# Softmax normalization of the layer-1 memory step moved from VectorE to GpSimd, with the GpSimd query and key copies reordered around it

A Trainium2 kernel in raw Bass, reviewed for correctness before it was run.

## The reference

~~~python
import math
import jax, jax.numpy as jnp
from jax import lax
import numpy as np
D_MODEL = 1024
BATCH = 1
SEQ = 512
DEPTH = 2
HEAD_DIM = 64
N_GROUPS = D_MODEL // HEAD_DIM
N_MEM_HEADS = 4
N_MIX_HEADS = N_GROUPS - N_MEM_HEADS
D_MIX = N_MIX_HEADS * HEAD_DIM
D_MEM = N_MEM_HEADS * HEAD_DIM
CHUNK = 128
Q_BLOCK = 128
N_MEM_TOKENS = 256
D_FF = 4 * D_MODEL
N_A_LAYERS = DEPTH - DEPTH // 2
N_B_LAYERS = DEPTH // 2
DN_ALPHA = (2 * DEPTH) ** 0.25
DN_BETA = (8 * DEPTH) ** -0.25
LN_EPS = 1e-5
kernel_name = "yoco_gmlp_fox_memory_hybrid"
def layer_norm(x, g, b):
    xf = x.astype(jnp.float32)
    mu = jnp.mean(xf, axis=-1, keepdims=True)
    var = jnp.mean(jnp.square(xf - mu), axis=-1, keepdims=True)
    y = (xf - mu) * lax.rsqrt(var + LN_EPS)
    return (y * g.astype(jnp.float32) + b.astype(jnp.float32)).astype(x.dtype)
def chunked_sgu(u, v, w_s, b_s):
    bsz, s, g, dh = v.shape
    n_chunks = s // CHUNK
    causal = jnp.tril(jnp.ones((CHUNK, CHUNK), dtype=bool))
    w = jnp.where(causal[None], w_s, jnp.zeros_like(w_s))
    vc = v.reshape(bsz, n_chunks, CHUNK, g, dh)
    mixed = jnp.einsum('gts,bnsgd->bntgd', w, vc) + b_s.T[None, None, :, :, None]
    return u * mixed.reshape(bsz, s, g, dh)
def fox_attention(q, k, v, logcum):
    bsz, s, h, dh = q.shape
    n_blk = s // Q_BLOCK
    scale = 1.0 / math.sqrt(dh)
    qb = q.reshape(bsz, n_blk, Q_BLOCK, h, dh).transpose(1, 0, 2, 3, 4)
    cb = logcum.reshape(bsz, h, n_blk, Q_BLOCK).transpose(2, 0, 1, 3)
    kpos = jnp.arange(s)
    def one_block(args):
        qi, ci, i = args
        sc = jnp.einsum('bqhd,bkhd->bhqk', qi, k).astype(jnp.float32) * scale
        sc = sc + ci[..., None] - logcum[:, :, None, :]
        qpos = i * Q_BLOCK + jnp.arange(Q_BLOCK)
        mask = kpos[None, :] <= qpos[:, None]
        sc = jnp.where(mask[None, None], sc, -jnp.inf)
        p = jax.nn.softmax(sc, axis=-1)
        return jnp.einsum('bhqk,bkhd->bqhd', p.astype(v.dtype), v)
    out = lax.map(one_block, (qb, cb, jnp.arange(n_blk)))
    return out.transpose(1, 0, 2, 3, 4).reshape(bsz, s, h, dh)
def memory_attention(qm, mk, mv):
    scale = 1.0 / math.sqrt(qm.shape[-1])
    sc = jnp.einsum('bshd,bmhd->bhsm', qm, mk).astype(jnp.float32) * scale
    p = jax.nn.softmax(sc, axis=-1)
    out = jnp.einsum('bhsm,bmhd->bshd', p.astype(mv.dtype), mv)
    return out.reshape(qm.shape[0], qm.shape[1], D_MEM)
def sq_relu_mlp(x, w_up, w_down):
    h = jnp.square(jax.nn.relu(x @ w_up))
    return h @ w_down
def setup_inputs(seed: int = 0) -> dict:
    key = jax.random.key(seed)
    ks = jax.random.split(key, 20)
    f32 = jnp.float32
    d = D_MODEL
    nrm = lambda k, shp: jax.random.normal(k, shp, f32)
    x = nrm(ks[0], (BATCH, SEQ, d))
    mem = nrm(ks[1], (BATCH, N_MEM_TOKENS, d))
    a_w_in = nrm(ks[2], (N_A_LAYERS, d, 2 * D_MIX + D_MEM)) * d ** -0.5
    a_sgu_ln_g = 1.0 + 0.02 * nrm(ks[3], (N_A_LAYERS, D_MIX))
    a_sgu_ln_b = 0.02 * nrm(ks[4], (N_A_LAYERS, D_MIX))
    a_w_s = nrm(ks[5], (N_A_LAYERS, N_MIX_HEADS, CHUNK, CHUNK)) * (0.5 * CHUNK ** -0.5)
    a_b_s = 1.0 + 0.02 * nrm(ks[6], (N_A_LAYERS, N_MIX_HEADS, CHUNK))
    kv_wk = nrm(ks[7], (d, D_MIX)) * d ** -0.5
    kv_wv = nrm(ks[8], (d, D_MIX)) * d ** -0.5 * DN_BETA
    kv_wf = nrm(ks[9], (d, N_MIX_HEADS)) * d ** -0.5
    kv_w = jnp.concatenate([kv_wk, kv_wv, kv_wf], axis=-1)
    kv_b_f = jnp.linspace(1.0, 6.0, N_MIX_HEADS, dtype=f32) + 0.01 * nrm(ks[10], (N_MIX_HEADS,))
    b_w_q = nrm(ks[11], (N_B_LAYERS, d, D_MIX + D_MEM)) * d ** -0.5
    mk = nrm(ks[12], (DEPTH, d, D_MEM)) * d ** -0.5
    mv = nrm(ks[13], (DEPTH, d, D_MEM)) * d ** -0.5 * DN_BETA
    mem_w_kv = jnp.concatenate([mk, mv], axis=-1)
    w_o = nrm(ks[14], (DEPTH, D_MIX + D_MEM, d)) * (D_MIX + D_MEM) ** -0.5 * DN_BETA
    ln_g = 1.0 + 0.02 * nrm(ks[15], (DEPTH, 2, d))
    ln_b = 0.02 * nrm(ks[16], (DEPTH, 2, d))
    w_up = nrm(ks[17], (DEPTH, d, D_FF)) * d ** -0.5
    w_down = nrm(ks[18], (DEPTH, D_FF, d)) * D_FF ** -0.5 * DN_BETA
    return {"x": x, "mem": mem, "a_w_in": a_w_in, "a_sgu_ln_g": a_sgu_ln_g,
            "a_sgu_ln_b": a_sgu_ln_b, "a_w_s": a_w_s, "a_b_s": a_b_s,
            "kv_w": kv_w, "kv_b_f": kv_b_f, "b_w_q": b_w_q, "mem_w_kv": mem_w_kv,
            "w_o": w_o, "ln_g": ln_g, "ln_b": ln_b, "w_up": w_up, "w_down": w_down}
def reference(x, mem, a_w_in, a_sgu_ln_g, a_sgu_ln_b, a_w_s, a_b_s, kv_w, kv_b_f,
              b_w_q, mem_w_kv, w_o, ln_g, ln_b, w_up, w_down):
    bsz, s, _ = x.shape
    m = mem.shape[1]
    k_sh = v_sh = logcum = None
    for layer in range(DEPTH):
        if layer < N_A_LAYERS:
            z = x @ a_w_in[layer]
            zu = jax.nn.gelu(z[..., :D_MIX])
            zv = layer_norm(jax.nn.gelu(z[..., D_MIX:2 * D_MIX]), a_sgu_ln_g[layer], a_sgu_ln_b[layer])
            qm = z[..., 2 * D_MIX:]
            mix = chunked_sgu(zu.reshape(bsz, s, N_MIX_HEADS, HEAD_DIM),
                              zv.reshape(bsz, s, N_MIX_HEADS, HEAD_DIM),
                              a_w_s[layer], a_b_s[layer]).reshape(bsz, s, D_MIX)
        else:
            if layer == N_A_LAYERS:
                kvf = x @ kv_w
                k_sh = kvf[..., :D_MIX].reshape(bsz, s, N_MIX_HEADS, HEAD_DIM)
                v_sh = kvf[..., D_MIX:2 * D_MIX].reshape(bsz, s, N_MIX_HEADS, HEAD_DIM)
                f_logit = kvf[..., 2 * D_MIX:].astype(jnp.float32) + kv_b_f.astype(jnp.float32)
                logcum = jnp.cumsum(jax.nn.log_sigmoid(f_logit), axis=1).transpose(0, 2, 1)
            j = layer - N_A_LAYERS
            z = x @ b_w_q[j]
            q = z[..., :D_MIX].reshape(bsz, s, N_MIX_HEADS, HEAD_DIM)
            qm = z[..., D_MIX:]
            mix = fox_attention(q, k_sh, v_sh, logcum).reshape(bsz, s, D_MIX)
        mkv = mem @ mem_w_kv[layer]
        mk = mkv[..., :D_MEM].reshape(bsz, m, N_MEM_HEADS, HEAD_DIM)
        mv = mkv[..., D_MEM:].reshape(bsz, m, N_MEM_HEADS, HEAD_DIM)
        mo = memory_attention(qm.reshape(bsz, s, N_MEM_HEADS, HEAD_DIM), mk, mv)
        y = jnp.concatenate([mix, mo], axis=-1) @ w_o[layer]
        x = layer_norm(DN_ALPHA * x + y, ln_g[layer, 0], ln_b[layer, 0])
        x = layer_norm(DN_ALPHA * x + sq_relu_mlp(x, w_up[layer], w_down[layer]),
                       ln_g[layer, 1], ln_b[layer, 1])
    return x
_drawn_inputs = setup_inputs
def setup_inputs(seed=0):
    import zlib
    import numpy as np
    out = dict(_drawn_inputs(seed))
    spreads = {}
    factors = {'mem': 4.469, 'a_sgu_ln_g': 28.711, 'a_sgu_ln_b': 29.714, 'a_b_s': 8.0, 'mem_w_kv': 3.627}
    for name, (base, spread) in spreads.items():
        noise = np.random.default_rng([zlib.crc32(name.encode()), seed]).standard_normal(out[name].shape)
        drawn = base * np.exp(spread * noise) if base else spread * noise
        out[name] = __import__('jax').numpy.asarray(drawn.astype(out[name].dtype))
    for name, factor in factors.items():
        out[name] = (out[name] * factor).astype(out[name].dtype)
    return out
~~~

## The kernel before

This version passed the check below.

Parts that the change does not touch are left out, as marked.

~~~python
from contextlib import ExitStack
import concourse.bass as bass
from concourse import mybir
from concourse.alu_op_type import AluOpType as ALU
ACT = mybir.ActivationFunctionType
AX = mybir.AxisListType
F32 = mybir.dt.float32
F32R = mybir.dt.float32r
P = 128
HALF = P // 2
MASKED = -1.0e37
LN_EPS = 1e-5
class Pos:
    def __init__(self, base, trip=None, step=0):
        self.base, self.trip, self.step = base, trip, step
    def at(self, off=0, mul=1):
        n = self.base * mul + off
        return n if self.trip is None else self.trip * (self.step * mul) + n
    def half(self, off=0):
        n = (self.base + off) // 2
        return n if self.trip is None else self.trip * (self.step // 2) + n
    def plus(self, off):
# ... lines 23 to 31 left out
def trunk_kernel(nc, x, mem, a_w_in, a_sgu_ln_g, a_sgu_ln_b, a_w_s, a_b_s, kv_w, kv_b_f, b_w_q,
                 mem_w_kv, w_o, ln_g, ln_b, w_up, w_down, out):
    _, T, D = x.shape
    M = mem.shape[1]
    KT = D // P
    TT = T // P
    MT = M // P
    HEADS = a_w_s.shape[1]
    PAIRS = HEADS // 2
    DMIX = HEADS * HALF
    MEMPAIRS = (D - DMIX) // P
    FF = w_up.shape[2]
    FT = FF // P // 2
    SCALE = float(HALF) ** -0.5
    ALPHA = float(2 * w_up.shape[0]) ** 0.25
    assert (T, D, M, HEADS, FF) == (512, 1024, 256, 12, 4096) and a_w_s.shape[2] == P
    B_MEM = [[0, 1, 2, 3], [26, 27, 92, 93]]
    G_MEM = [[0, 1, 2, 3], [30, 31, 82, 83]]
    B_AV = G_AV = 4
    B_AQ = G_AQ = 10
    B_AU = G_AU = 12
    B_WO, G_WO = [18, 114], [18, 104]
    B_UP = [[28, 60], [122, 154]]
    G_UP = [[32, 56], [116, 140]]
    B_DN = [[44, 76], [138, 170]]
    G_DN = [[48, 72], [132, 156]]
    B_BQ, G_BQ = 94, 84
    B_FOX, G_FOX = 96, 86
    WHOLE = [4, 6, 4]
    G_LN = [G_WO[0], G_DN[0][1], G_WO[1]]
    SPLIT_UNITS = [24, 25, 90, 91, 120, 121]
    AHEAD_UNITS = [28, 29, 94, None, 124, 125]
    EARLY_UNITS = [26, 27, 28, 29, 30, 31, 92, 93, 94, 122, 123, 124, 125]
    PART0, SQ0, ADD0 = [0, 4, 6], [0, 12, 22], [0, 9, 16]
    HT = T // 2
    STEP_A, STEP_B, STEP_FOX, STEP_LAST = 0, 2, 3, 8
    T_MEM, T_MV, T_AV, T_PAR, T_WS = [0, 31], [4, 35], 5, 11, 12
    T_STEP = [15, 20]
    LATE = 4
    H_MEM, H_MV, H_WS = [0, 24], [4, 28], 5
    H_STEP = [8, 13]
    Q_MEM, Q_AQ, Q_BQ = [0, 4], 2, 6
    ctx = ExitStack()
    with ctx:
        def psum(name):
            return ctx.enter_context(nc.psum_tensor(name, [P, 512], F32))
        def sem(name):
            return ctx.enter_context(nc.semaphore(name))
# ... lines 80 to 112 left out
        row_sum = put("row_sum", [P, 16], F32)
        inv_sum = put("inv_sum", [P, 16], F32)
        sgu_stats = put("sgu_stats", [P, TT, PAIRS // 2, 6], F32)
        sgu_mv = put("sgu_mv", [P, TT, 2], F32)
# ... lines 117 to 122 left out
        v_tmp = put("v_tmp", [P, 2, T], F32)
        probs = put("probs", [P, 2, T], F32)
        top = base[0] + (128 - base[0]) % 512
        mix_hi = put("mix_hi", [P, KT, T], F32R, top)
# ... lines 127 to 234 left out
        sc_done, max_done, exp_done = sem("sc_done"), sem("max_done"), sem("exp_done")
        inv_done, probs_ready = sem("inv_done"), sem("probs_ready")
        pv_done, mix_hi_ready, mix_ready = sem("pv_done"), sem("mix_hi_ready"), sem("mix_ready")
        vt_done, vt_hi, vt_ready = sem("vt_done"), sem("vt_hi"), sem("vt_ready")
# ... lines 239 to 287 left out
        def tr_index(s, u):
            return s.times(8, T_STEP[s.base >= STEP_B] + u)
        def hi_index(s, u):
            return s.times(8, H_STEP[s.base >= STEP_B] + u)
        def fox(s):
            return STEP_FOX <= s.base <= STEP_LAST
        def double(s):
            return s.trip is None and s.base == STEP_B
        def step_kind(s):
            return s.plus(-STEP_FOX) if fox(s) else s
# ... lines 298 to 307 left out
        def other_rows(head):
            return own_rows(1 - head)
        def double_places(pair):
            return (pn_hi, pn_lo) if pair else (pm_hi, pm_lo)
        def turned_places(s, u):
            head, i, n = u // TT, u % TT, keys(s, u)
# ... lines 314 to 387 left out
        def _(pe):
# ... lines 389 to 485 left out
            def turn(s, u):
                pe.wait_ge(probs_ready, s.at(u + 1, 8))
                tiles = [probs[:, u % 2, j * P:(j + 1) * P] for j in range(keys(s, u))]
                transposes(tr_index(s, u), tiles[::-1] if fox(s) and u >= TT else tiles)
            def attend_pair(s, pair):
                pe.wait_ge(tr_free, tr_index(s, pair * TT + TT - 1).at(1))
                wait(pe, mix_ready, s.at(pair - 1, 2))
                ph, pl = double_places(pair)
                own = slice(pair * P, (pair + 1) * P)
                for head in range(2):
                    if pair == 0 and head == 1:
                        pe.wait_ge(f_step, 1)
                    for j in range(MT):
# ... lines 499 to 531 left out
            def pair_step(s, b=None, g=None, values=None, extra=None):
                at = [0, 5, 7] if s.base in (STEP_A, STEP_B) else [0, 3, 6]
                at += [8, 11, 14, 16, 18, 19, 21, 24]
                def filler(n):
# ... lines 536 to 552 left out
                turn(s, 7)
                if s.base == STEP_B:
                    cumulate()
                filler(9)
# ... lines 557 to 595 left out
            def out_start(layer, c, n):
                def ready(n):
                    if layer:
                        pe.wait_ge(mix_ready, 2 * STEP_B + n + 1 if n < 2 else 2 * (STEP_FOX + n - 2) + 2)
                    elif n < 2:
                        pe.wait_ge(mix_ready, 2 * n + 2)
# ... lines 602 to 777 left out
            def cumulate():
                pe.wait_ge(f_act, 3)
                pe.wait_ge(f_step, 5)
                pe.wait_ge(tri_set, 2)
                pe.wait_ge(exp_done, 8 * STEP_B + 7)
                for t in range(TT):
                    span = tri_r[:, 0:T - t * P]
# ... lines 785 to 837 left out
            pe.wait_ge(lf_ones, 2)
            pair_step(Pos(STEP_B), Pos(B_FOX), Pos(G_FOX), values=Pos(0))
            with pe.Fori(0, 2) as i:
                for j in range(2):
# ... lines 842 to 851 left out
        def _(act):
# ... lines 853 to 894 left out
            def exponentials(s, u):
# ... lines 896 to 899 left out
                if double(s):
                    for head in range(2):
                        own, column = slice(head * M, (head + 1) * M), slice(2 * u + head, 2 * u + head + 1)
                        last = act.activation(probs[:, u % 2, own], sc[u % 2][:, own], ACT.Exp, bias=neg_max[:, column],
                                              accum_out=row_sum[:, column])
                    last.then_inc(exp_done, 1)
                    return
                act.activation(probs[:, u % 2, 0:n], sc[u % 2][:, 0:n], ACT.Exp, bias=neg_max[:, u:u + 1],
                               accum_out=row_sum[:, u:u + 1]).then_inc(exp_done, 1)
            def turned_probs(s, u):
# ... lines 910 to 922 left out
            def step_projection(s, b, g, c):
                if s.base < STEP_B:
                    plain(b, g, u_t[:, g.base - G_AU, :])
                else:
# ... lines 927 to 932 left out
            def pair_step(s, b=None, g=None, values=None, late=None):
                mixing = b is not None and s.base < STEP_B
                reading = b is not None and s.base >= STEP_B
                for u in range(8):
                    if mixing and u in (0, 3, 6):
# ... lines 938 to 1170 left out
            for c in range(MEMPAIRS):
                if c:
                    prepare(Pos(B_BQ + c + 1))
                memory_queries(Pos(B_BQ + c), Pos(G_BQ + c), c)
            memory_values(1)
            act.wait_ge(tri_set, 1)
            act.copy(tri_r[:, :], tri_f[:, :]).then_inc(tri_set, 1)
            act.wait_ge(f_step, 2)
            act.activation(f_exp[:, :, :], f_abs[:, :, :], ACT.Exp).then_inc(f_act, 1)
            act.wait_ge(f_act, 1)
            act.activation(f_ln[:, :, :], f_exp[:, :, :], ACT.Ln, bias=1.0).then_inc(f_act, 1)
            act.wait_ge(f_step, 4)
            act.wait_ge(lf_zeroed, 2)
            for r in range(0, P, 32):
                last = act.copy(lf_hi[:, :, r:r + HEADS], f_sp[:, :, :])
            last.then_inc(f_act, 1)
            pair_step(Pos(STEP_B), Pos(B_FOX), Pos(G_FOX), values=Pos(0))
            with act.Fori(0, 2) as i:
                for j in range(2):
                    pair_step(Pos(STEP_FOX + j, i, 2), Pos(B_FOX + 3 * (j + 1), i, 6),
                              Pos(G_FOX + 3 * (j + 1), i, 6), values=Pos(j + 1, i, 2))
            pair_step(Pos(7), Pos(B_FOX + 15), Pos(G_FOX + 15), values=Pos(5))
            pair_step(Pos(STEP_LAST), late=Pos(B_WO[1] + 1))
            out_projection(1)
            act.dma_start(g_out[:, :], ln_g[1, 1:2, :].broadcast_to([P, D])).then_inc(out_landed, 16)
            act.dma_start(b_out[:, :], ln_b[1, 1:2, :].broadcast_to([P, D])).then_inc(out_landed, 16)
            prepare(Pos(B_UP[1][0] + 2))
            finish(2, 1, range(KT))
            prepare(Pos(B_UP[1][0] + 3))
            feed_forward(1)
            for t in range(TT):
                act.wait_ge(y_step, 2 * t + 1)
                act.activation(y_root[:, t:t + 1], y_mv[:, t, 1:2], ACT.Sqrt, bias=eps[:, 0:1]).then_inc(y_rooted, 1)
            act.wait_ge(y_done, 2 * TT)
            act.dma_start(out[0, (TT - 1) * P:TT * P, D // 2:D], y_nat[:, TT - 1, D // 2:D]).then_inc(y_stored, 16)
        @block.vector
        def _(dve):
            def rest(target, whole, hi):
                return dve.tensor_tensor(target, whole, hi.bitcast(F32), ALU.subtract)
            def prepare(b):
                if b.trip is None and b.base >= B_DN[1][1] + 2 * KT:
                    return
                dve.wait_ge(w_hi_ready, b.at(1))
                hi, lo = weights(b)
                rest(lo, w_raw[:, b.slot], hi).then_inc(w_split, 1)
            def prepare_row(k):
                b = Pos(B_DN[1][1] + k)
                hi, lo = down_parts(k)
                dve.wait_ge(w_hi_ready, b.at(1))
                rest(lo, w_raw[:, b.slot].rearrange("p k n -> p (k n)"), hi).then_inc(w_split, 1)
            def turned_lo(t, h, target, hi, source=None):
                dve.wait_ge(tr_hi, h.at(1))
                rest(target, tr[t.slot][:, :] if source is None else source, hi).then_inc(tr_free, 1)
            def halves(g, q, targets, his, scale=1.0):
                dve.wait_ge(qk_hi, q.at(1))
                for head in range(2):
                    source = proj[g.slot][own_rows(head), 0:his[head].shape[-1]]
                    if scale == 1.0:
                        last = rest(targets[head], source, his[head])
                    else:
                        last = dve.scalar_tensor_tensor(out=targets[head], in0=source, scalar=scale, in1=his[head].bitcast(F32),
                                                        op0=ALU.mult, op1=ALU.subtract)
                last.then_inc(proj_free[g.slot], 1)
            def memory_lo(layer, n):
                pair = slice(2 * n, 2 * n + 2)
                turned_lo(Pos(T_MEM[layer] + n), Pos(H_MEM[layer] + n), mem_lo[layer][:, pair], mem_hi[layer][:, pair],
                          mem_bank[layer][n][:, :].rearrange("p (k m) -> p k m", k=2))
            def memory_keys(layer, c):
                halves(Pos(G_MEM[layer][c]), Pos(Q_MEM[layer] + c),
                       [mk_rest[own_rows(head), 2 * c + head, :] for head in range(2)],
                       [mk_twice[own_rows(head), 2 * c + head, :] for head in range(2)])
            def memory_queries(g, q, c):
                halves(g, q, [qm[other_rows(head), 2 * c + head, :] for head in range(2)],
                       [qm[own_rows(head), 2 * c + head, :] for head in range(2)], SCALE)
            def memory_values(layer):
                turned_lo(Pos(T_MV[layer]), Pos(H_MV[layer]), mv_lo[:, :, :], mv_hi[:, :, :],
                          tr[T_MV[layer] % 2][:, :].rearrange("p (m c) -> p m c", m=MT))
            def row_max(s, u):
                dve.wait_ge(sc_done, s.at(u + 1, 8))
                if double(s):
                    dve.tensor_reduce(neg_max[:, 2 * u:2 * u + 2], sc[u % 2][:, :].rearrange("p (h m) -> p h m", h=2), AX.X, ALU.max,
                                      negate=True).then_inc(max_done, 1)
                    return
                dve.tensor_reduce(neg_max[:, u:u + 1], sc[u % 2][:, 0:keys(s, u) * P], AX.X, ALU.max,
                                  negate=True).then_inc(max_done, 1)
            def normalize(s, u):
                own = probs[:, u % 2, 0:keys(s, u) * P]
                dve.wait_ge(exp_done, s.at(u + 1, 8))
                if double(s):
                    dve.reciprocal(inv_sum[:, 2 * u:2 * u + 2], row_sum[:, 2 * u:2 * u + 2]).then_inc(inv_done, 1)
                    dve.wait_ge(inv_done, s.at(u + 1, 8))
                    for head in range(2):
                        part = probs[:, u % 2, head * M:(head + 1) * M]
                        last = dve.tensor_scalar(part, part, inv_sum[:, 2 * u + head:2 * u + head + 1], None, ALU.mult)
                    last.then_inc(probs_ready, 1)
                    return
                dve.reciprocal(inv_sum[:, u:u + 1], row_sum[:, u:u + 1]).then_inc(inv_done, 1)
                dve.wait_ge(inv_done, s.at(u + 1, 8))
                dve.tensor_scalar(own, own, inv_sum[:, u:u + 1], None, ALU.mult).then_inc(probs_ready, 1)
            def turned_probs(s, u):
                n, t = keys(s, u), tr_index(s, u)
                hi, lo = turned_places(s, u)
                turned_lo(t, hi_index(s, u), lo, hi,
                          tr[t.slot][:, 0:n * P].rearrange("p (j t) -> p j t", j=n))
            def attended(s, head):
                rows = slice(head * HALF, (head + 1) * HALF)
                dve.wait_ge(mix_hi_ready, s.at(head + 1, 2))
                if double(s):
                    for part in range(2):
                        last = rest(mix_lo[own_rows(part), PAIRS + head, :], pv[part][own_rows(part), :], mix_hi[own_rows(part), PAIRS + head, :])
                    last.then_inc(mix_ready, 1)
                    return
                tile = bass.ds(step_tile(s), 1)
                rest(mix_lo[rows, tile, :], pv[head][rows, :].rearrange("p (a t) -> p a t", a=1),
                     mix_hi[rows, tile, :]).then_inc(mix_ready, 1)
            def gate_count(i):
                dve.wait_ge(tr_free, Pos(0, i, 2).at(T_AV + 2) if i is not None else T_AV + PAIRS)
                for n in range(TT):
                    if i is None:
                        dve.bn_stats(sgu_stats[:, n, PAIRS // 2 - 1], z_nat[:, n, DMIX - 2 * P:DMIX]).then_inc(bn_counted, 1)
                    else:
                        dve.bn_stats(sgu_stats[:, n, bass.ds(i, 1), :].rearrange("p a s -> p (a s)"),
                                     z_nat[:, n, bass.ds(i * (2 * P), 2 * P)]).then_inc(bn_counted, 1)
            def gate_stats(n):
                dve.wait_ge(bn_counted, TT * (PAIRS // 2))
                dve.bn_aggr(sgu_mv[:, n], sgu_stats[:, n]).then_inc(bn_step, 1)
            def gate_scale(n):
                if n == 0:
                    dve.wait_ge(sgu_landed, 64)
                dve.wait_ge(bn_step, n + 1)
                dve.scalar_tensor_tensor(out=z_nat[:, n], in0=z_nat[:, n], scalar=sgu_mv[:, n, 0:1], in1=g_all[:, :],
                                         op0=ALU.subtract, op1=ALU.mult).then_inc(zn_ready, 1)
            def gate_root():
                dve.wait_ge(bn_root, 1)
                dve.reciprocal(sgu_rstd[:, :], sgu_root[:, :]).then_inc(bn_step, 1)
            def gate_norm(n):
                dve.wait_ge(bn_step, TT + 1)
                dve.wait_ge(zn_ready, n + 1)
                dve.scalar_tensor_tensor(out=z_nat[:, n], in0=z_nat[:, n], scalar=sgu_rstd[:, n:n + 1], in1=b_all[:, :],
                                         op0=ALU.mult, op1=ALU.add).then_inc(zg_ready, 1)
            def fox_query(pair, g, head):
                j, rows = pair.slot, own_rows(head)
                dve.wait_ge(fox_q_hi, pair.at(head + 1, 2))
                last = dve.scalar_tensor_tensor(out=qs[other_rows(head), j, head, :], in0=proj[g.slot][rows, :], scalar=SCALE,
                                                in1=qs[rows, j, head, :].bitcast(F32), op0=ALU.mult, op1=ALU.subtract)
                if head:
                    last.then_inc(proj_free[g.slot], 1)
            def fox_key(pair, g, head):
                j, rows = pair.slot, own_rows(head)
                dve.wait_ge(fox_k_hi, pair.at(head + 1, 2))
                last = rest(kc[rows, j, head, :], proj[g.slot][rows, :], ks[rows, j, head, :])
                if head:
                    last.then_inc(proj_free[g.slot], 1)
            def cum_rows(pair):
                dve.wait_ge(f_step, 6)
                for head in range(2):
                    rows = other_rows(head)
                    last = dve.tensor_scalar(kc[rows, pair.slot, head, :], cum[rows, :].bitcast(F32),
                                             head_rows[rows, bass.ds(pair.at(), 1)], None, ALU.mult)
                last.then_inc(row_ready, 1)
            def pair_step(s, b=None, g=None, values=None, late=None):
                mixing = b is not None and s.base < STEP_B
                reading = b is not None and s.base >= STEP_B
                if ahead(s):
                    row_max(s, 0)
                for u in range(8):
                    if not ahead(s):
                        row_max(s, u)
                    if mixing and u in (0, 3, 6):
                        prepare(b.plus(u // 3 + 1))
                    if reading and u in (0, 4):
                        prepare(b.plus(u // 4 + 1))
                    if late is not None and u == 1:
                        prepare(late)
                    if ahead(s):
                        if u + 1 < 8:
                            row_max(s, u + 1)
                        normalize(s, u)
                    if u >= 2:
                        turned_probs(s, u - 2)
                    if not ahead(s):
                        normalize(s, u)
                    if s.base == STEP_A and 1 <= u <= TT:
                        gate_norm(u - 1)
                    if reading and u in (2, 3):
# ... lines 1356 to 1364 left out
                if double(s):
# ... lines 1366 to 1368 left out
                    last.then_inc(f_step, 1)
                if s.base >= STEP_B and values is not None:
                    cum_rows(values)
                attended(s, 1)
# ... lines 1373 to 1376 left out
            def residual(n, b, g, j, first=True, target=None):
                tile = x32_tile(j)
                dve.wait_ge(w_used, b.at(1))
                dve.scalar_tensor_tensor(out=tile if target is None else target, in0=tile, scalar=ALPHA if first else 1.0, in1=proj[g.slot][:, :],
                                         op0=ALU.mult, op1=ALU.add).then_inc(proj_free[g.slot], 1)
            def shift_tiles(n, g):
                for j in range(2):
                    dve.wait_ge(proj_free[j], g // 2 + 1)
                    dve.tensor_tensor(x32[:, j], x32[:, j], shift[:, :], ALU.subtract).then_inc(shifted, 1)
            def shifted_residual(n, b, g, j, first=True):
                tile = x32_tile(j)
                if first:
                    dve.scalar_tensor_tensor(out=tile, in0=tile, scalar=ALPHA, in1=shift[:, :],
                                             op0=ALU.mult, op1=ALU.subtract).then_inc(pre_shifted, 1)
                else:
                    dve.tensor_tensor(tile, tile, shift[:, :], ALU.subtract).then_inc(pre_shifted, 1)
# ... lines 1393 to 1395 left out
            def pre_shift(n, j):
                if n % 2:
                    dve.tensor_tensor(x32[:, j], x32[:, j], shift[:, :], ALU.subtract).then_inc(pre_shifted, 1)
                else:
                    dve.scalar_tensor_tensor(out=x32[:, j], in0=x32[:, j], scalar=ALPHA, in1=shift[:, :],
                                             op0=ALU.mult, op1=ALU.subtract).then_inc(pre_shifted, 1)
            def part_residual(n, b, j, h):
                g, own = part_g(n, h, j), tokens(h)
# ... lines 1404 to 1409 left out
            def take_shift(n):
                dve.wait_ge(shift_done, n + 1)
                dve.tensor_scalar(shift[:, :], sc[0][:, :], 1.0 / P, None, ALU.mult).then_inc(shift_out, 1)
                dve.wait_ge(shift_out, n + 1)
            def moments(n, h):
                m, own = 2 * n + h, slice(2 * h, 2 * h + 2)
                dve.wait_ge(stat_done, 2 * m + 1)
                dve.tensor_scalar(ln_mean[:, own], stat[h][0][:, 0:2], 1.0 / D, None, ALU.mult).then_inc(ln_step, 1)
                dve.wait_ge(ln_step, 5 * m + 1)
                dve.tensor_tensor(ln_var[:, own], ln_mean[:, own], ln_mean[:, own], ALU.mult).then_inc(ln_step, 1)
                dve.wait_ge(ln_step, 5 * m + 2)
                dve.wait_ge(stat_done, 2 * m + 2)
                dve.scalar_tensor_tensor(out=ln_var[:, own], in0=stat[h][1][:, 0:2], scalar=1.0 / D, in1=ln_var[:, own],
                                         op0=ALU.mult, op1=ALU.subtract).then_inc(ln_step, 1)
                dve.wait_ge(ln_root, m + 1)
                dve.reciprocal(ln_rstd[:, own], ln_sqrt[:, own]).then_inc(ln_step, 1)
                dve.wait_ge(ln_step, 5 * m + 4)
                dve.tensor_tensor(ln_move[:, own], ln_mean[:, own], ln_rstd[:, own], ALU.mult).then_inc(ln_step, 1)
            def finish(n, h, between={}):
                m, own = 2 * n + h, tokens(h)
# ... lines 1430 to 1434 left out
                for k in range(KT):
                    dve.tensor_tensor(x32[:, k, own], x32[:, k, own], stat[h][0][:, 0:HT], ALU.mult).then_inc(fin_scaled, 1)
                    if k != 1:
                        move(max(k - 1, 0))
# ... lines 1439 to 1441 left out
            def feed_forward(layer):
                for half in range(2):
                    def up(tile):
# ... lines 1445 to 1450 left out
                        wide = relu[:, tile.slot:tile.slot + 1, :]
                        dve.tensor_tensor(raw, wide, wide, ALU.mult).then_inc(relu_sq, 1)
                        dve.wait_ge(relu_sq, h.at(1))
                        dve.wait_ge(h_hi_ready, h.at(1))
# ... lines 1455 to 1586 left out
            for j in range(PAIRS + 1):
                if j == 2:
                    prepare(Pos(B_WO[0] + 1))
                for c in range(2):
# ... lines 1591 to 1596 left out
                    for head in range(2):
                        rows = slice(head * HALF, (head + 1) * HALF)
                        last = dve.tensor_tensor(gated(j, c)[rows].rearrange("p (n t) -> p n t", n=2), mixed[rows, :, head],
                                                 u_t[rows, j, c * 2 * P:(c + 1) * 2 * P].rearrange("p (n t) -> p n t", n=2), ALU.mult)
                    last.then_inc(sgu_gated, 1)
                if 0 < j < PAIRS - 1:
# ... lines 1603 to 1627 left out
            dve.scalar_tensor_tensor(out=f_abs[:, :, :], in0=f_log[:, :, :], scalar=-1.0, in1=f_log[:, :, :],
                                     op0=ALU.mult, op1=ALU.min).then_inc(f_step, 1)
            dve.tensor_scalar(f_neg[:, :, :], f_log[:, :, :], -1.0, 0.0, ALU.mult, ALU.max).then_inc(f_step, 1)
            dve.wait_ge(f_step, 3)
            dve.wait_ge(f_act, 2)
# ... lines 1633 to 1638 left out
            last.then_inc(f_step, 1)
            pair_step(Pos(STEP_B), Pos(B_FOX), Pos(G_FOX), values=Pos(0))
            with dve.Fori(0, 2) as i:
                for j in range(2):
# ... lines 1643 to 1651 left out
            for t in range(TT):
# ... lines 1653 to 1659 left out
                for c, part in enumerate(halves_of):
                    dve.scalar_tensor_tensor(out=y_nat[:, t, part], in0=rows_of[t][c][:, :], scalar=y_mv[:, t, 0:1],
                                             in1=g_out[:, part], op0=ALU.subtract, op1=ALU.mult).then_inc(y_centred, 1)
                dve.wait_ge(y_rooted, t + 1)
                dve.reciprocal(y_rstd[:, t:t + 1], y_root[:, t:t + 1]).then_inc(y_step, 1)
                dve.wait_ge(y_step, 2 * t + 2)
                for c, part in enumerate(halves_of):
                    dve.wait_ge(y_centred, 2 * t + c + 1)
                    dve.scalar_tensor_tensor(out=y_nat[:, t, part], in0=y_nat[:, t, part], scalar=y_rstd[:, t:t + 1],
                                             in1=b_out[:, part], op0=ALU.mult, op1=ALU.add).then_inc(y_done, 1)
        @block.gpsimd
        def _(pool):
            steps = [0]
            def behind(instruction):
                steps[0] += 1
                instruction.then_inc(pool_step, 1)
                pool.wait_ge(pool_step, steps[0])
            def trunk_lo(m, k, own=slice(0, T)):
                pool.wait_ge(x_hi_ready, KT * m + k + 1)
                if m:
                    pool.wait_ge(fin_ready, KT * (m - 1) + k + 1)
                pool.tensor_tensor(x_lo[:, k, own], x32[:, k, own], x_hi[:, k, own].bitcast(F32), ALU.subtract).then_inc(x_ready, 1)
            pool.memset(eps[:, :], LN_EPS)
            behind(pool.memset(ident[:, :], 0.0))
            pool.affine_select(out=ident[:, :], in_=ident[:, :], compare_op=ALU.not_equal, fill=1.0, base=0,
                               pattern=[[-1, P]], channel_multiplier=1).then_inc(const_ready, 1)
            behind(pool.memset(causal[:, :], 0.0))
            pool.affine_select(out=causal[:, :], in_=causal[:, :], compare_op=ALU.is_ge, fill=MASKED, base=0,
                               pattern=[[-1, P]], channel_multiplier=1).then_inc(const_ready, 1)
            for head in range(2):
                pool.wait_ge(const_ready, 2 + head)
                pool.memset(mk_rest[other_rows(head), head:2 * MEMPAIRS:2, :].bitcast(F32), 0.0).then_inc(const_ready, 1)
            for k in range(KT):
                trunk_lo(0, k)
            pool.memset(bs_raw[0:64, :, :], 0.0).then_inc(bs_cleared, 1)
            pool.wait_ge(ws_landed, 16)
            pool.affine_select(out=ws_raw[:, :, :], in_=ws_raw[:, :, :], compare_op=ALU.is_ge, fill=0.0, base=0,
                               pattern=[[0, HEADS], [-1, P]], channel_multiplier=1).then_inc(ws_masked, 1)
            behind(pool.memset(head_rows[:, :], 0.0))
            for n, row in enumerate((64, 96, 1, 33)):
                last = pool.affine_select(out=head_rows[:, :], in_=head_rows[:, :], compare_op=ALU.not_equal, fill=1.0,
                                          base=-row, pattern=[[-2, PAIRS]], channel_multiplier=1)
                if n < 3:
                    behind(last)
            last.then_inc(const_ready, 1)
            pool.wait_ge(wf_landed, 32)
            pool.tensor_copy(wf_hi[:, :, :], wf_raw[:, :, :]).then_inc(wf_hi_ready, 1)
            pool.wait_ge(wf_hi_ready, 1)
            pool.tensor_tensor(wf_lo[:, :, :], wf_raw[:, :, :], wf_hi[:, :, :].bitcast(F32), ALU.subtract).then_inc(wf_ready, 1)
            def tile_there(n, j, g):
                if j.base < 2 and j.trip is None:
                    pool.wait_ge(shifted, 2 * n + j.base + 1)
                else:
                    pool.wait_ge(proj_free[g.slot], g.half(2))
            def add_tile(n, j, g):
                first = j.base == 1
                tile_there(n, j, g)
                for source, adds, sums, other in ((x32_tile(j), sum_added, total, x32[:, 0]),
                                                  (square[:, j.slot, :], sq_added, total_sq, square[:, 0])):
                    if sums is total_sq:
                        pool.wait_ge(sq_ready, j.at(SQ0[n] + 1))
                    if not first:
                        pool.wait_ge(adds, j.at(ADD0[n] - 1))
                    pool.tensor_tensor(sums[:, :], other if first else sums[:, :], source, ALU.add).then_inc(adds, 1)
            def add_part(n, j, h):
                g, own = part_g(n, h, j), tokens(h)
                pool.wait_ge(proj_free[g.slot], g.half(2))
                for source, adds, sums in ((x32[:, j, own], sum_added, total), (square[:, j % 2, own], sq_added, total_sq)):
                    if sums is total_sq:
                        pool.wait_ge(sq_ready, squared(n, j, h))
                    pool.wait_ge(adds, added(n, j, h) - 1)
                    pool.tensor_tensor(sums[:, own], sums[:, own], source, ALU.add).then_inc(adds, 1)
            def layer_norm(n):
                g = G_LN[n]
                tile_there(n, Pos(0), Pos(g))
                for j in range(1, WHOLE[n]):
                    add_tile(n, Pos(j), Pos(g + j))
                for j in range(WHOLE[n], KT - 1):
                    add_part(n, j, 0)
                for k in range(KT):
                    if n % 2 == 0 and k in (0, 2):
                        add_part(n, 4 + k // 2, 1)
                    if k == 3:
                        add_part(n, KT - 2, 1)
                    trunk_lo(2 * n + 1, k, tokens(0))
                for k in range(KT):
                    trunk_lo(2 * n + 2, k, tokens(1))
                if n == 1:
                    for part in (lf_hi, lf_lo):
                        pool.memset(part[:, :, :].bitcast(F32), 0.0).then_inc(lf_zeroed, 1)
                    behind(pool.memset(tri_f[:, :], 1.0))
                    pool.affine_select(out=tri_f[:, :], in_=tri_f[:, :], compare_op=ALU.is_ge, fill=0.0, base=0,
                                       pattern=[[1, T]], channel_multiplier=-1).then_inc(tri_set, 1)
                    pool.wait_ge(lf_zeroed, 2)
                    pool.wait_ge(tri_set, 1)
                    for head in range(2):
                        pool.memset(qc[other_rows(head), :, head, :].bitcast(F32), 1.0).then_inc(lf_ones, 1)
                        pool.wait_ge(lf_ones, head + 1)
            def copy_heads(pair):
                c = pair % 2
                for head in range(2):
                    rows = own_rows(head)
                    pool.wait_ge(fox_q_hi, 2 * pair + head + 1)
                    pool.tensor_copy(qc[rows, c, head, :], qs[rows, c, head, :]).then_inc(q_copied, 1)
                    pool.wait_ge(q_copied, 2 * pair + head + 1)
                for head in range(2):
                    pool.wait_ge(fox_k_hi, 2 * pair + head + 1)
                    pool.tensor_copy(ks[other_rows(head), c, head, :], ks[own_rows(head), c, head, :]).then_inc(k_copied, 1)
                    pool.wait_ge(k_copied, 2 * pair + head + 1)
            for n in range(2):
                layer_norm(n)
            for pair in range(PAIRS):
                copy_heads(pair)
            layer_norm(2)
_INS = ["x", "mem", "a_w_in", "a_sgu_ln_g", "a_sgu_ln_b", "a_w_s", "a_b_s", "kv_w", "kv_b_f", "b_w_q",
        "mem_w_kv", "w_o", "ln_g", "ln_b", "w_up", "w_down"]
def kernel(**inputs):
    import numpy as np
    import concourse.bacc as bacc
    from concourse.bass_utils import run_bass_kernel_spmd
    nc = bacc.Bacc("TRN2", target_bir_lowering=False, num_devices=1)
    arrays, args = {}, []
    for name in _INS:
        a = np.ascontiguousarray(inputs[name])
        arrays[f"in_{name}"] = a
        args.append(nc.dram_tensor(f"in_{name}", a.shape, mybir.dt.from_np(a.dtype), kind="ExternalInput").ap())
    out = nc.dram_tensor("out_y", inputs["x"].shape, F32, kind="ExternalOutput").ap()
    trunk_kernel(nc, *args, out)
    result = run_bass_kernel_spmd(nc, [arrays], core_ids=[0])
    return result.results[0]["out_y"]
~~~

## The change

In the double-width memory-attention step (`STEP_B`), VectorE carries row maxima, reciprocals, low-part splits and the first fox query and key work. The change leaves only the reciprocal on VectorE and gives the two per-head multiplies of `probs` to GpSimd, which is otherwise nearly idle there. GpSimd waits on `inv_done`, scales both heads in place and signals `probs_ready`, so TensorE's `turn` is unchanged. `copy_heads` is split into queries and keys: the first pair's queries are copied after the third normalization and its keys after the eighth.

~~~diff
--- before.py
+++ after.py
@@ -1257,13 +1257,8 @@
                 own = probs[:, u % 2, 0:keys(s, u) * P]
                 dve.wait_ge(exp_done, s.at(u + 1, 8))
                 if double(s):
                     dve.reciprocal(inv_sum[:, 2 * u:2 * u + 2], row_sum[:, 2 * u:2 * u + 2]).then_inc(inv_done, 1)
-                    dve.wait_ge(inv_done, s.at(u + 1, 8))
-                    for head in range(2):
-                        part = probs[:, u % 2, head * M:(head + 1) * M]
-                        last = dve.tensor_scalar(part, part, inv_sum[:, 2 * u + head:2 * u + head + 1], None, ALU.mult)
-                    last.then_inc(probs_ready, 1)
                     return
                 dve.reciprocal(inv_sum[:, u:u + 1], row_sum[:, u:u + 1]).then_inc(inv_done, 1)
                 dve.wait_ge(inv_done, s.at(u + 1, 8))
                 dve.tensor_scalar(own, own, inv_sum[:, u:u + 1], None, ALU.mult).then_inc(probs_ready, 1)
@@ -1754,23 +1749,37 @@
                     pool.wait_ge(tri_set, 1)
                     for head in range(2):
                         pool.memset(qc[other_rows(head), :, head, :].bitcast(F32), 1.0).then_inc(lf_ones, 1)
                         pool.wait_ge(lf_ones, head + 1)
-            def copy_heads(pair):
+            def copy_queries(pair):
                 c = pair % 2
                 for head in range(2):
                     rows = own_rows(head)
                     pool.wait_ge(fox_q_hi, 2 * pair + head + 1)
                     pool.tensor_copy(qc[rows, c, head, :], qs[rows, c, head, :]).then_inc(q_copied, 1)
                     pool.wait_ge(q_copied, 2 * pair + head + 1)
+            def copy_keys(pair):
+                c = pair % 2
                 for head in range(2):
                     pool.wait_ge(fox_k_hi, 2 * pair + head + 1)
                     pool.tensor_copy(ks[other_rows(head), c, head, :], ks[own_rows(head), c, head, :]).then_inc(k_copied, 1)
                     pool.wait_ge(k_copied, 2 * pair + head + 1)
+            def normalize(u):
+                pool.wait_ge(inv_done, Pos(STEP_B).at(u + 1, 8))
+                for head in range(2):
+                    part = probs[:, u % 2, head * M:(head + 1) * M]
+                    last = pool.tensor_scalar(part, part, inv_sum[:, 2 * u + head:2 * u + head + 1], None, ALU.mult)
+                last.then_inc(probs_ready, 1)
             for n in range(2):
                 layer_norm(n)
-            for pair in range(PAIRS):
-                copy_heads(pair)
+            for u in range(8):
+                normalize(u)
+                if u == 2:
+                    copy_queries(0)
+            copy_keys(0)
+            for pair in range(1, PAIRS):
+                copy_queries(pair)
+                copy_keys(pair)
             layer_norm(2)
 _INS = ["x", "mem", "a_w_in", "a_sgu_ln_g", "a_sgu_ln_b", "a_w_s", "a_b_s", "kv_w", "kv_b_f", "b_w_q",
         "mem_w_kv", "w_o", "ln_g", "ln_b", "w_up", "w_down"]
 def kernel(**inputs):
~~~

## The check

The check is the build for the chip, then a run in the instruction-level simulator with its race detector on. The run must end, and the outputs must be finite and agree with the reference within bounds. The ways it can end:

A. it passes
B. a data race: two accesses to the same memory (SBUF, PSUM or DRAM) that nothing orders, a PSUM bank conflict among them
C. a semaphore race: a wait that different increments can meet, or an increment or clear that is not ordered with a wait and can change what the wait sees
D. deadlock or hang: instructions wait on each other for ever, whether the build finds the cycle, the simulator stops, or the run times out
E. NaN or inf turns up in an output or on the way
F. wrong values: finite, but they differ from the reference by more than the check allows
G. a read of memory that was never written or still holds another tile's data, or an access out of bounds
H. the build refuses the kernel: no space, an operand or instruction that the hardware rules do not allow, or a check of the builder such as low-precision accumulation
I. the chip stops the program with an error

## The review, before the run

**GpSimd queue order (highest risk).** Pool now runs `layer_norm(1)`, `normalize(0..2)`, `copy_queries(0)`, `normalize(3..7)`, `copy_keys(0)`.
- `copy_queries(0)` waits for `fox_q_hi` 1 and 2, and `normalize(3)` sits behind it. A cycle would need ACT's second query increment to depend on `probs_ready` 20.
- `pair_step` on TensorE spreads 24 projection units over `at = [0, 5, 7, 8, 11, ...]`. If `filler(n)` covers `at[n]` to `at[n+1]`, the query's eight units end with `filler(2)`. `filler(9)` follows `turn(s, 7)`, so `filler(2)` should sit near `turn(s, 0)`.
- VectorE bounds ACT as well. Its query work is guarded by `if reading and u in (2, 3)`, presumably one head per trip, before `row_max(s, 5)` in either ordering. In the passing version ACT must therefore have raised `fox_q_hi` to 2 before `exponentials(s, 5)`.
- Reusing a `probs` slot up to `exponentials(s, 4)` needs only `turn` 0 to 2, hence `normalize(0..2)`, which Pool has issued. No cycle appears.
- `copy_keys(0)` comes after all eight normalizations. Its consumer should be the fox scores, which TensorE issues after `turn(s, 7)`.
- `layer_norm(1)` ends with the `lf_ones` increments, and TensorE waits `lf_ones >= 2` before this step. Pool is therefore free when the step starts.

**Counts.** `Pos(2).at(u + 1, 8)` is 17 to 24.
- `inv_done` still rises once per unit on VectorE: 16 before the step and 24 after it.
- `probs_ready` rises once per unit: VectorE gives 1–16, Pool 17–24, VectorE 25 onward. `turn` waits for 17 to 24 in this step.

**Two incrementers of `probs_ready`.**
- Pool's 17th follows VectorE's reciprocal for unit 0, which VectorE issues after its own 16th increment.
- VectorE's 25th comes after `attended(s, 1)` of this step. That waits for ACT's copy of pair 1's output, which needs every turned tile, and so TensorE's wait at 24. The two engines' increments cannot swap.

**`probs`.**
- ACT writes it and raises `exp_done`. VectorE waits for that before the reciprocal, and Pool waits for `inv_done`. Pool's read of ACT's data is ordered through VectorE.
- TensorE reads after `probs_ready`. Whatever protected TensorE's read from ACT's next write also covers Pool's earlier write.
- Only the second of Pool's two multiplies increments. The Trainium skill's GPSIMD Engine Reference says each core finishes its share of one instruction before the next, and that completion needs all eight cores. The second completion therefore covers the first. The `eps` memset, which carries no increment, already relies on this.
- The two multiplies touch disjoint columns, so no Pool-to-Pool dependency lacks a wait.

**`inv_sum` and `row_sum`.**
- Both are `[P, 16]` and the double step uses columns 0–15 once each, so VectorE running ahead overwrites nothing.
- Fox steps rewrite `inv_sum` columns 0–7. Pool's reads precede `probs_ready` 24, and VectorE reaches fox only after the chain above.
- ACT's reuse of `row_sum` follows VectorE's reciprocal through `max_done`.

**Removed VectorE wait.** No shown VectorE operation in this step reads data whose only fence was that `inv_done` wait. `cum_rows` has its own `f_step` wait. Non-double steps keep theirs.

**Operands.** The multiply uses fp32 SBUF tiles and a `[P, 1]` fp32 scalar. The skill's PSUM page bars GpSimd from PSUM, and neither `probs` nor `inv_sum` is there. Slices are `head * M` with M = 256 inside T = 512. All bytes were written by ACT or VectorE.

**Numerics.** It is the same fp32 multiply by the same reciprocal.

**Later pairs.** Pairs 1 to 5 keep the queries-then-keys order and the same thresholds.

Least trust: `copy_queries(0)` between `normalize(2)` and `normalize(3)`, because ACT's exact placement of `fox_q_hi` is in lines left out. The bound from VectorE's order narrows it. A smaller doubt is the first use of `tensor_scalar` on this engine.

Chances: A 87%, B 3%, C 2%, D 4%, E 0.5%, F 1%, G 0.5%, H 1.5%, I 0.5%.

Forecast: A.

## The result

The version failed with a data race.

~~~text
RaceCondition: Serialization hazard (Pool instruction with Q7 core 4 writing SBUF partitions 64-79 then Pool instruction with Q7 core 0 writing SBUF partitions 64-79): the earlier instruction is Pool instruction #117 and engine Pool is only synchronized with Pool instructions through #113 when the current instruction issues; two Q7 cores both reading, or both writing, the same 16 SBUF partitions at the same time can corrupt data and hang the Pool engine (seen on trn2 hardware). Make the Pool engine wait for the earlier instruction's completion before it issues the current one.
Earlier instruction:
I-9644 :  PL TensorScalarPtr out=[dt.float32@probs_81_set+768:[[1024, 128], [1, 256]]] in=[dt.float32@probs_81_set+768:[[1024, 128], [1, 256]], dt.float32@inv_sum_71_set+15:[[16, 128], [1, 1]]] op0=AluOpType.mult reverse0=False op1=AluOpType.bypass reverse1=False apply_transpose=False is_tensor_scalar_addr=False is_scalar_tensor_tensor=False is_tensor_tensor_scan=False negate_second_output=False  update:S[probs_ready]++1
Current instruction:
I-9646 :  PL TensorCopy wait:S[fox_k_hi]>=1 out=[dt.float32r@ks_105_set+131072:[[2048, 64], [1, 512]]] in=[dt.float32r@ks_105_set:[[2048, 64], [1, 512]]]  update:S[k_copied]++1
~~~

## The repair

A later version passed the same check. Against the failing version:

~~~diff
--- before.py
+++ after.py
@@ -1763,18 +1763,20 @@
                     pool.wait_ge(fox_k_hi, 2 * pair + head + 1)
                     pool.tensor_copy(ks[other_rows(head), c, head, :], ks[own_rows(head), c, head, :]).then_inc(k_copied, 1)
                     pool.wait_ge(k_copied, 2 * pair + head + 1)
             def normalize(u):
                 pool.wait_ge(inv_done, Pos(STEP_B).at(u + 1, 8))
                 for head in range(2):
                     part = probs[:, u % 2, head * M:(head + 1) * M]
                     last = pool.tensor_scalar(part, part, inv_sum[:, 2 * u + head:2 * u + head + 1], None, ALU.mult)
                 last.then_inc(probs_ready, 1)
+                if u in (2, 7):
+                    pool.wait_ge(probs_ready, Pos(STEP_B).at(u + 1, 8))
             for n in range(2):
                 layer_norm(n)
             for u in range(8):
                 normalize(u)
                 if u == 2:
                     copy_queries(0)
             copy_keys(0)
             for pair in range(1, PAIRS):
                 copy_queries(pair)
~~~

## Why

**The two instructions.** The earlier one writes `probs` at offset 768, with scalar `inv_sum+15`. 768 is slot 1 of 512 columns plus 256, so `u % 2` is 1 and `head` is 1. 15 is `2 * u + head`, so u is 7. It is the last multiply of `normalize(7)`, and it carries the `probs_ready` increment.

The current one is a `TensorCopy` that waits for `fox_k_hi` to reach 1, which is `2 * pair + head + 1` for pair 0 and head 0. It is the first copy of `copy_keys(0)`:

`pool.tensor_copy(ks[other_rows(head), c, head, :], ks[own_rows(head), c, head, :])`

Its input starts at offset 0 and covers 64 partitions. Its output starts at 131072, which is 64 rows of 2048, so it writes partitions 64 to 127.

**The hazard.** Each Q7 core serves 16 partitions. The multiply spans all 128 partitions, so core 4 writes 64–79. The copy moves rows across halves, and by the message core 0 then writes 64–79. The tensors differ, and the message names no shared byte. The conflict is two cores writing one group of 16 partitions.

Program order on Pool does not order one core against another. Core 0 may finish its share of the multiply and begin the copy while core 4 is still multiplying.

**What failed to order them.** `normalize` ends in `last.then_inc(probs_ready, 1)`, and Pool does not wait on it. The copy waits only on `fox_k_hi`, a signal about the key data. The message says Pool is synchronized only through #113.

If these numbers count Pool's instructions one by one, #116 is the other multiply of u = 7, #115 and #114 are u = 6, and #113 is the second of u = 5. That fits a chain through the reuse of slot 1. The wait for `inv_done` 24 follows `exponentials(s, 7)`, which may overwrite the slot only after `turn(s, 5)`, and that turn waited for `probs_ready` 22. The waits inside `exponentials` are left out above, so this chain is a fit and not a proof.

**Why the earlier version passed.** There `copy_keys`' work directly followed the query copies, each closed by `pool.wait_ge(q_copied, ...)`. Before those stood the `qc` memsets, each closed by `pool.wait_ge(lf_ones, head + 1)`. Splitting `copy_heads` and placing `normalize(3)` to `normalize(7)` in between put unwaited writes in front of a copy that crosses halves.

**The repair.** For u = 7 it adds `pool.wait_ge(probs_ready, Pos(STEP_B).at(u + 1, 8))`, a wait for 24. In this step the 24th increment is the completion of that very multiply, and completion needs all eight cores. So the wait holds the copy until core 4 is done. This cures the hazard; it does not merely silence the check. It cannot deadlock on Pool, because Pool has already issued the increment.

For u = 2 the same line waits for 19 before `copy_queries(0)`. That copy reads and writes the same `rows`, and the failing run passed it without an objection before reaching `copy_keys(0)`. This half is therefore not shown to be needed. A repair with u = 7 alone is not run.

The removal of VectorE's multiplies, the `inv_done` handoff and the counts of `probs_ready` are not at fault in themselves; the fault is that the moved multiplies stand unwaited in front of the key copy. They are unchanged in the version that passed.

**Not settled.** Whether the query copies passed because each core kept its own partitions, or because another wait already ordered them, is not shown. How far apart the two writes would fall in time is not shown either.

## On a chip

Harm is possible: the tool message says such overlapping writes can corrupt data and hang the Pool engine, as seen on trn2 hardware. The Trainium skill's GPSIMD Engine Reference supports the mechanism, since it says consecutive Pool instructions are no barrier between Q7 cores, though what it measured is a stale read and not two writes. Whether this kernel's timing would bring the two writes together is not shown.

## The review in hindsight

The step that went wrong is "The two multiplies touch disjoint columns, so no Pool-to-Pool dependency lacks a wait." It compared the multiplies only with each other and took disjoint bytes to be enough. The Pool instruction after the last multiply was examined only for deadlock and for its consumer ("`copy_keys(0)` comes after all eight normalizations").

The review did state that each core finishes its share of one instruction before the next, but used it only to show that the second completion covers the first. It did not ask whether Pool ever waits for that completion. `normalize` in the new code has no such wait.

The shown code was enough to raise the suspicion. `ks[other_rows(head), ...]` filled from `ks[own_rows(head), ...]`, with `return own_rows(1 - head)`, is a copy from one head's rows to the other's. The Pool writes that most closely preceded this copy before the change, the `qc` memsets and the query copies, were each followed by a wait on their own increment; the moved multiplies were the exception.

The review's findings on counts, on the two incrementers of `probs_ready` and on the order against `copy_queries(0)` agree with the repaired version, which passed with those counts and that order unchanged and only a wait added in `normalize`. Its choice of least trusted place was one copy too early.

## What to carry to other kernels

When work is moved onto GpSimd, look at the next Pool instruction and ask which Q7 core handles which partitions in each. If an instruction reads one group of partitions and writes another, check what holds it until the earlier Pool instructions that touch either group have completed, and what holds the Pool instructions after it, even when they share no tensor. An increment meant for another engine does not order Pool against itself until Pool waits on it, or on something that itself waited for it. When a function is split and its parts are spread out, check which wait used to stand directly in front of each part.
